# A change to a kernel

A Trainium2 kernel in Tile. Each change is traced through the code before it is run; then its result is given, and at the end why.

## The inputs

From the reference program:

~~~python
D_MODEL = 1024
BATCH = 1
SEQ = 512
DEPTH = 2
HEAD_DIM = 64
D_MIX = D_MODEL
N_MIXERS = 4
N_GROUP_HEADS = D_MIX // (N_MIXERS * HEAD_DIM)
QB = 128
NEG = -1e30
TINY = 1e-30
BIG = 1e9
RMS_EPS = 1e-6
SWA_HEADS = N_GROUP_HEADS
SWA_KV_HEADS = 2
SWA_WINDOW = 128
MLA_HEADS = N_GROUP_HEADS
MLA_Q_RANK = 3 * D_MODEL // 16
MLA_KV_RANK = D_MODEL // 8
MLA_NOPE = 64
MLA_ROPE = 32
MLA_V = 64
ROPE_THETA = 10000.0
NSA_HEADS = N_GROUP_HEADS
NSA_CMP_LEN = 32
NSA_CMP_STRIDE = 16
NSA_CMP_HIDDEN = 128
NSA_SEL_BLOCK = 64
NSA_TOPN = 16
NSA_WINDOW = 512
NSA_N_BRANCH = 3
MOBA_HEADS = N_GROUP_HEADS
MOBA_BLOCK = 256
MOBA_TOPK = 3
D_FF = 4 * D_MODEL
N_ALIBI = SWA_HEADS + NSA_HEADS + MOBA_HEADS
N_ADA = 6
SWA_COLS = (SWA_HEADS + 2 * SWA_KV_HEADS) * HEAD_DIM
MLA_COLS = MLA_Q_RANK + MLA_KV_RANK + MLA_ROPE
NSA_COLS = NSA_HEADS * HEAD_DIM + 2 * NSA_N_BRANCH * HEAD_DIM + NSA_N_BRANCH * NSA_HEADS
MOBA_COLS = 3 * MOBA_HEADS * HEAD_DIM
~~~

The reference program's inputs, by name, type and shape:

~~~text
x: float32 [1, 512, 1024]
c: float32 [1, 1024]
norm_mix_g: float32 [2, 1024]
norm_mlp_g: float32 [2, 1024]
w_ada: float32 [2, 1024, 6144]
b_ada: float32 [2, 6144]
w_in: float32 [2, 1024, 2284]
w_out: float32 [2, 1024, 1024]
swa_sinks: float32 [2, 4]
mla_q_norm_g: float32 [2, 192]
mla_kv_norm_g: float32 [2, 128]
mla_w_uq: float32 [2, 192, 384]
mla_w_ukv: float32 [2, 128, 512]
nsa_cmp_pos_k: float32 [2, 32, 64]
nsa_cmp_pos_v: float32 [2, 32, 64]
nsa_cmp_k_w1: float32 [2, 2048, 128]
nsa_cmp_k_w2: float32 [2, 128, 64]
nsa_cmp_v_w1: float32 [2, 2048, 128]
nsa_cmp_v_w2: float32 [2, 128, 64]
w_up: float32 [2, 1024, 4096]
w_down: float32 [2, 4096, 1024]
final_norm_g: float32 [1024]
~~~

## The kernel

This version passes the check below. Parts that the changes do not touch are left out, as marked.

~~~python
import math
from contextlib import ExitStack
import numpy as np
import concourse.bass as bass
import concourse.tile as tile
from concourse import mybir
from concourse._compat import with_exitstack
F32 = mybir.dt.float32
F32R = mybir.dt.float32r
AF = mybir.ActivationFunctionType
ALU = mybir.AluOpType
AX = mybir.AxisListType
PSUM = bass.MemoryType.PSUM
P = 128
S = 512
D = 1024
KT = D // P
DEPTH = 2
NQ = S // P
NEG = -1e30
TINY = 1e-30
EPS = 1e-6
BIGPOS = 3.0e38
VL = 103
OFF_NMIX, OFF_NMLP, OFF_BADA, OFF_QG, OFF_KVG, OFF_POS, OFF_SINK = 0, 8, 16, 64, 66, 67, 99
OFF_FIN = DEPTH * VL
OFF_C = OFF_FIN + 8
NV = OFF_C + 8
MLA_SCALE = 96 ** -0.5
GELU_K = math.sqrt(2.0 / math.pi)
def wbytes_views(raw, k, n):
    return raw[:, 0 : k * n].rearrange("p (k n) -> p k n", k=k)
class Weights:
    def __init__(self, nc, raw_pool, hl_pool, load_ahead, split_ahead):
        self.nc = nc
        self.raw_pool, self.hl_pool = raw_pool, hl_pool
        self.load_ahead, self.split_ahead = load_ahead, split_ahead
        self.src, self.raws, self.parts = [], {}, {}
        self.pool_lo = False
        self.other_pool = {}
        self.n_load = self.n_split = self.n_get = 0
    def add(self, ap, k, n, split=True, rows=P):
        self.src.append((ap, k, n, split, rows))
    def _load(self):
        i = self.n_load
        ap, k, n, split, rows = self.src[i]
        raw = self.raw_pool.tile([P, 1024], F32, tag="raw", name=f"raw{i}")
        v = wbytes_views(raw, k, n)
        self.nc.sync.dma_start(v[0:rows], ap)
        self.raws[i] = v
        self.n_load += 1
    def _split(self):
# ... lines 53 to 55 left out
        ap, k, n, split, rows = self.src[i]
        raw = self.raws.pop(i)
        if split:
            pool, nb = self.other_pool.get(i, (self.hl_pool, None))
            hi = pool.tile([P, 1024], F32R, tag="whi", name=f"whi{i}", bufs=nb)
            lo = pool.tile([P, 1024], F32R, tag="wlo", name=f"wlo{i}", bufs=nb)
# ... lines 62 to 70 left out
        self.n_split += 1
    def get(self):
        i = self.n_get
        self.n_get += 1
        while self.n_load < min(len(self.src), i + 1 + self.load_ahead):
            self._load()
        while self.n_split < min(len(self.src), i + 1 + self.split_ahead):
            self._split()
        return self.parts.pop(i)
@with_exitstack
def layer_stack(ctx: ExitStack, tc: tile.TileContext, a, out):
    nc = tc.nc
    cons = ctx.enter_context(tc.tile_pool(name="cons", bufs=1))
    rawp = ctx.enter_context(tc.tile_pool(name="rawp", bufs=4))
    hlp = ctx.enter_context(tc.tile_pool(name="hlp", bufs=4))
    hsp = ctx.enter_context(tc.tile_pool(name="hsp", bufs=16))
    smp = ctx.enter_context(tc.tile_pool(name="smp", bufs=2))
    wkp = ctx.enter_context(tc.tile_pool(name="wkp", bufs=2))
    psA = ctx.enter_context(tc.tile_pool(name="psA", bufs=3, space=PSUM))
    psS = ctx.enter_context(tc.tile_pool(name="psS", bufs=2, space=PSUM))
    psT = ctx.enter_context(tc.tile_pool(name="psT", bufs=2, space=PSUM))
    psO = ctx.enter_context(tc.tile_pool(name="psO", bufs=1, space=PSUM))
    def mmbank(name):
        return psA.tile([P, 512], F32, tag="mm", name=name)
    def tmp_tile(name):
        return wkp.tile([P, S], F32, tag="tmp", name=name, bufs=4)
    vecs = cons.tile([P, NV], F32, name="vecs")
    nc.sync.dma_start(vecs, a["vecs"])
    X = {}
    dram = ctx.enter_context(tc.tile_pool(name="dram", bufs=1, space=bass.MemoryType.DRAM))
    xsave = dram.tile([P, KT, S], F32, name="xsave")
    ident = cons.tile([P, P], F32, name="ident")
    ones = cons.tile([P, 1], F32, name="ones")
    nc.gpsimd.memset(ones, 1.0)
    mhalf = cons.tile([P, 8], F32, name="mhalf")
    nc.gpsimd.memset(mhalf, -0.5)
    cs = cons.tile([P, S], F32, name="cs")
    maskL = cons.tile([P, S], F32, name="maskL")
    cbias = cons.tile([P, 16, 32], F32, name="cbias")
    cmask = cons.tile([P, 4, 32], F32, name="cmask")
    bmask = cons.tile([P, 4], F32, name="bmask")
    csum = cons.tile([P, 32], F32, name="csum")
    nc.sync.dma_start(ident, a["ident"])
    def load_consts():
        nc.sync.dma_start(cs, a["cs"])
        nc.sync.dma_start(maskL, a["maskL"])
        nc.sync.dma_start(cbias, a["cbias"])
        nc.sync.dma_start(cmask, a["cmask"])
        nc.sync.dma_start(bmask, a["bmask"])
        nc.sync.dma_start(csum, a["csum"])
    cact = cons.tile([P, KT], F32, name="cact")
    cv = vecs[:, OFF_C : OFF_C + KT]
    ce = smp.tile([P, KT], F32, name="ce")
    nc.scalar.activation(ce, cv, AF.Exp, scale=-1.0)
# ... lines 125 to 127 left out
    cb = cons.tile([P, D], F32, name="cb")
    for half in range(2):
        ps = psA.tile([P, 512], F32, tag="mm", name="cbp")
# ... lines 131 to 137 left out
    mod = [cons.tile([P, 6, KT], F32, name=f"mod{l}") for l in range(DEPTH)]
    W = Weights(nc, rawp, hlp, 3, 3)
    def ada_cols(w, l, part, m):
        off = l * VL + OFF_BADA + 8 * part + m
        nc.vector.tensor_tensor_reduce(
            out=w, in0=w, in1=cb, scale=1.0, scalar=vecs[:, off : off + 1],
            op0=ALU.mult, op1=ALU.add, accum_out=mod[l][:, part, m : m + 1],
        )
    def ada_start(pool, m):
        raw = pool.tile([P, 2, 1024], F32, tag="ada0", name="ada0", bufs=4)
        nc.sync.dma_start(raw, a["wadaP"][m])
        for part in (1, 0):
            ada_cols(raw[:, part, :], 0, part, m)
# ... lines 151 to 153 left out
    last = {}
    def ada_step(n=1, after=None):
        for _ in range(n):
            i = ada_state["i"]
            if i >= len(ada_todo):
                return
            if ada_state["pool"] is None:
                raw = rawp.tile([P, 1024], F32, tag="raw", name="adaw")
            else:
                raw = ada_state["pool"].tile([P, 1024], F32, tag="adaw", name="adaw", bufs=2)
            nc.sync.dma_start(raw, a["wadaD"][i])
            if after is None:
                ada_cols(raw, *ada_todo[i])
            else:
                with tc.issue_after(after.ins):
                    ada_cols(raw, *ada_todo[i])
            ada_state["i"] += 1
    H2 = S // 2
    def cols(half):
        return slice(0, S) if half is None else slice(half * H2, half * H2 + H2)
    class Sums:
        def __init__(self):
            self.acc = wkp.tile([P, S], F32, tag="sqacc", name="sqacc", bufs=1)
            self.done = set()
        def add(self, k, half=None):
            for hv in (0, 1) if half is None else (half,):
                first = hv not in self.done
                self.done.add(hv)
            c = cols(half)
            if first:
                nc.scalar.activation(self.acc[:, c], X["x"][:, k, c], AF.Square)
            else:
                sq = tmp_tile("sq")
                nc.scalar.activation(sq[:, c], X["x"][:, k, c], AF.Square)
                nc.vector.tensor_tensor(self.acc[:, c], self.acc[:, c], sq[:, c], op=ALU.add)
    def rstd_cols(ps, n, scale_cols):
        v = smp.tile([P, 8], F32, tag="rsv", name="rsv")
        for c0, c1, sc in scale_cols:
            nc.vector.tensor_scalar(
                v[:, c0:c1], ps[:, c0:c1], sc, EPS, op0=ALU.mult, op1=ALU.add
            )
        r = smp.tile([P, 8], F32, tag="rs", name="rs")
        nc.gpsimd.tensor_tensor(r[:, 0:n], v[:, 0:n], mhalf[:, 0:n], op=ALU.pow)
        return r
    def bcast_cols(ps, r, c0, n):
        for j in range(n):
            nc.tensor.matmul(
                ps[:, j * P : (j + 1) * P],
                r[:, c0 + j : c0 + j + 1].to_broadcast([P, P]), ident,
                start=True, stop=True,
            )
    def sbank(name):
        return psS.tile([P, 512], F32, tag="sc", name=name)
    def norm_bcast(sums, half):
        ps = sbank("rsb")
        for j in range(2):
            js = slice(half * H2 + j * P, half * H2 + (j + 1) * P)
            nc.tensor.matmul(ps[:, 256 + j : 257 + j], sums.acc[:, js], ones, start=True, stop=True)
        r = rstd_cols(ps[:, 256:258], 2, [(0, 2, 1.0 / D)])
        bcast_cols(ps, r, 0, 2)
        return ps[:, 0:H2]
    def norm_cols(l, goff, psc):
        gs = smp.tile([P, KT], F32, tag="gs", name="gs")
        nc.vector.scalar_tensor_tensor(
            gs, mod[l][:, psc, :], 1.0, vecs[:, l * VL + goff : l * VL + goff + KT],
            op0=ALU.add, op1=ALU.mult,
        )
        return gs
    def norm_tile(hh, k, c, rsb, gk, shk):
        t = tmp_tile("ht")
        nc.vector.scalar_tensor_tensor(t[:, c], X["x"][:, k, c], gk, rsb, op0=ALU.mult, op1=ALU.mult)
        hi, lo = hh[k]
        nc.scalar.activation(hi[:, c], t[:, c], AF.Identity, bias=shk)
        nc.vector.scalar_tensor_tensor(
            lo[:, c], t[:, c], shk, hi[:, c].bitcast(F32), op0=ALU.add, op1=ALU.subtract
        )
    def h_tiles(pool, tag, bufs):
        return [
            tuple(pool.tile([P, S], F32R, tag=tag, name=f"h{x}", bufs=bufs) for x in ("hi", "lo"))
            for _ in range(KT)
        ]
    class Norm:
        def __init__(self, sums, l, goff, psh, psc, pool, tag, bufs):
            self.sums, self.l, self.psh = sums, l, psh
            self.mk = lambda: h_tiles(pool, tag, bufs)
            self.gs = lambda: norm_cols(l, goff, psc)
            self.hh = None
        def half(self, hv):
            rsb = norm_bcast(self.sums, hv)
            if self.hh is None:
                self.hh = self.mk()
                self.gcols = self.gs()
            for k in range(KT):
                norm_tile(
                    self.hh, k, cols(hv), rsb, self.gcols[:, k : k + 1],
                    mod[self.l][:, self.psh, k : k + 1],
                )
    def mm3(ps, w, h, k, first, last, c=slice(0, S)):
        wh, wl = w
        hh, hl = h
        nc.tensor.matmul(ps, wh[:, k, :], hh[:, c], start=first, stop=False)
        nc.tensor.matmul(ps, wh[:, k, :], hl[:, c], start=False, stop=False)
        nc.tensor.matmul(ps, wl[:, k, :], hh[:, c], start=False, stop=last)
    HEAD = 3
    def proj_head(hs, evacs, step=None):
        evacs, rest = evacs[:HEAD], evacs[HEAD:]
        ws = [W.get() for _ in evacs]
# ... lines 261 to 270 left out
        proj_T(hs, rest, step)
    def proj_T(hs, evacs, step=None):
        for f in evacs:
            w = W.get()
            ps = mmbank("pj")
            for k in range(KT):
                mm3(ps, w, hs[k], k, k == 0, k == KT - 1)
            f(ps)
            if step is not None:
                step()
    def proj_x(ks, l, part, sums, norm, save=False):
        def update(ps, m, half):
            c = cols(half)
            last["dve"] = nc.vector.scalar_tensor_tensor(
                X["x"][:, m, c], ps, mod[l][:, part, m : m + 1], X["x"][:, m, c], op0=ALU.mult, op1=ALU.add
            )
            if sums is not None:
                sums.add(m, half)
            if save and (half is None or half == 1):
                nc.sync.dma_start(xsave[:, m, :], X["x"][:, m, :])
        n_full = KT if sums is None else KT - HEAD
        for m in range(n_full):
# ... lines 293 to 296 left out
            update(ps, m, None)
            if part == 5 and l == 0:
                ada_step(1 + m % 2, last["dve"])
        if sums is None:
            return
        ws = [W.get() for _ in range(HEAD)]
        for half in range(2):
            for g in range(HEAD):
                ps = mmbank("px")[:, 0:H2]
                for i, k in enumerate(ks):
                    mm3(ps, ws[g], ks[k], k, i == 0, i == KT - 1, cols(half))
                update(ps, n_full + g, half)
            norm(half)
    def split(hi, lo, src, scale=None):
        nc.scalar.activation(hi, src, AF.Copy)
        last["dve"] = nc.vector.tensor_tensor(lo, src, hi.bitcast(F32), op=ALU.subtract)
    def attention_layer(l, n1, finish):
        vb = l * VL
        W.pool_lo = True
        wT = a["winT"]
        early = (5, 3, 4, 9, 8, 6) if l == 0 else (5, 3, 4, 9, 8)
        for i in early:
            W.add(wT[l, i], KT, P)
        for kv in range(2):
            for g in range(2):
                W.add(a["cw1"][l, kv, :, 8 * g : 8 * g + 8, :], 8, P, split=False)
        if l:
            W.add(wT[l, 6], KT, P)
        for k0, k1 in ((0, 3), (3, 6), (6, 8)):
            W.add(a["winA"][l, :, k0:k1, :], k1 - k0, 268)
        W.add(a["wuq"][l], 2, 512)
        W.add(a["wukv"][l], 1, 512)
        for i in (7, 12, 13, 10, 11):
            W.add(wT[l, i], KT, P)
        W.add(a["winB"][l, :, 0:4, :], 4, 256)
        W.add(a["winB"][l, :, 4:8, :], 4, 256)
        for i in (2, 0, 1):
            W.add(wT[l, i], KT, P)
        for m in range(8):
            W.add(a["wout"][l, m], KT, P)
        if l == 0:
            with tc.tile_pool(name="start", bufs=1) as pool:
                hs, pss = start(pool, 6)
            load_consts()
        else:
            hs = n1.hh
        with ExitStack() as es:
            qp = es.enter_context(tc.tile_pool(name=f"qp{l}", bufs=1))
            sp = es.enter_context(tc.tile_pool(name=f"sp{l}", bufs=2))
            o_tiles = [None] * 8
            def otile(i):
                if o_tiles[i] is None:
                    o_tiles[i] = qp.tile([P, S], F32, tag="o", name=f"o{i}", bufs=4)
                return o_tiles[i]
            def bias_tile(name, h0, n=2, w=512):
                t = qp.tile([P, n, w], F32, tag="bias", name=name, bufs=2)
                nc.sync.dma_start(t, a[name][:, h0 : h0 + n, :])
                return t
            def q_evac(dst, i):
                def f(ps):
                    for h in range(2):
                        q = qp.tile([P, S], F32R, tag="Q", name="q", bufs=6)
                        r, o = slice(64 * h, 64 * h + 64), slice(64 - 64 * h, 128 - 64 * h)
                        nc.scalar.activation(q[r], ps[r], AF.Copy, scale=0.125)
                        nc.vector.scalar_tensor_tensor(
                            q[o], ps[r], 0.125, q[r].bitcast(F32), op0=ALU.mult, op1=ALU.subtract
                        )
                        dst[2 * i + h] = q
                return f
            def k_evac(dst, i, dup_lo=False):
                def f(ps):
                    kl = None
                    for h in range(2):
                        kh = qp.tile([P, S], F32R, tag="KH", name="kh", bufs=6)
                        r, o = slice(64 * h, 64 * h + 64), slice(64 - 64 * h, 128 - 64 * h)
                        nc.scalar.activation(kh[r], ps[r], AF.Copy)
                        nc.scalar.activation(kh[o], ps[r], AF.Copy)
                        if kl is None or dup_lo:
                            kl = qp.tile([P, S], F32R, tag="KL", name="kl", bufs=4)
                        nc.vector.tensor_tensor(kl[r], ps[r], kh[r].bitcast(F32), op=ALU.subtract)
                        if dup_lo:
                            nc.vector.tensor_tensor(kl[o], ps[r], kh[r].bitcast(F32), op=ALU.subtract)
                        dst[2 * i + h] = (kh, kl)
                return f
            def v_evac(v, j, ps, nh):
                src = ps[:, 0 : 64 * nh].rearrange("p (h d) -> p h d", h=nh)
                nc.scalar.activation(v[:, j, :, 0, :], src, AF.Copy)
                nc.vector.tensor_tensor(
                    v[:, j, :, 1, :], src, v[:, j, :, 0, :].bitcast(F32), op=ALU.subtract
                )
            def proj_N(ncols, step, evac):
                ws = [W.get() for _ in range(-(-KT // step))]
                for j in range(NQ):
                    ps = mmbank("pn")
                    o = ps[:, 0:ncols]
                    for k in range(KT):
                        wh, wl = ws[k // step]
                        hh, hl = hs[k]
                        js = slice(j * P, (j + 1) * P)
                        kk = k % step
                        nc.tensor.matmul(o, hh[:, js], wh[:, kk, :], start=(k == 0), stop=False)
                        nc.tensor.matmul(o, hh[:, js], wl[:, kk, :], start=False, stop=False)
                        nc.tensor.matmul(o, hl[:, js], wh[:, kk, :], start=False, stop=(k == KT - 1))
                    evac(j, ps)
            pending = []
            def flush():
                for f in pending:
                    f()
                pending.clear()
            def normalise(e, r, n):
                if n >= 3 - l:
                    nc.vector.tensor_scalar_mul(e, e, r)
                else:
                    nc.scalar.activation(e, e, AF.Copy, scale=r)
            def softmax(scores, widths, biases, scale, init, post):
                nm = smp.tile([P, 4], F32, tag="nm", name="nm", bufs=4)
                den = smp.tile([P, 4], F32, tag="den", name="den", bufs=4)
                rc = smp.tile([P, 4], F32, tag="rc", name="rc", bufs=4)
                es_ = []
                for n in range(NQ):
                    w = widths[n]
                    ps = psS.tile([P, 512], F32, tag="sc", name="sc")
                    scores(n, ps[:, 0:w])
                    e = sp.tile([P, w], F32, tag=f"e{n}", name=f"e{n}")
                    nc.vector.tensor_tensor_reduce(
                        out=e, in0=ps[:, 0:w], in1=biases[n],
                        scale=(scale if isinstance(scale, float) else scale[:, n : n + 1]),
                        scalar=init, op0=ALU.add, op1=ALU.min, accum_out=nm[:, n : n + 1],
                    )
# ... lines 426 to 438 left out
                    else:
                        snk = post[1]
                        se = smp.tile([P, 1], F32, tag="se", name="se", bufs=4)
# ... lines 442 to 448 left out
            def pv(po, vsrc, p, banks, first, last):
                prods = []
                for bi, bank in enumerate(banks):
                    pt = psT.tile([P, 512], F32, tag="pt", name="pt")
# ... lines 453 to 463 left out
                    ph = sp.tile([P, wide], F32R, tag=f"ph{wide}", name=f"ph{bi}")[:, 0:c]
                    pl = sp.tile([P, wide], F32R, tag=f"pl{wide}", name=f"pl{bi}")[:, 0:c]
# ... lines 466 to 468 left out
                for i, (j, q0, ph, pl) in enumerate(prods):
# ... lines 470 to 476 left out
                    else:
                        nc.tensor.matmul(half, vh, pl, start=False, stop=False)
                        nc.tensor.matmul(full, vhl, ph, start=False, stop=end)
            def o_evac(po, mixer, h):
                ot = otile(2 * mixer + h // 2)
                r = slice(64 * (h % 2), 64 * (h % 2) + 64)
                tmp = tmp_tile("otmp")
                nc.scalar.activation(tmp[0:64], po[64:128], AF.Copy)
                nc.vector.tensor_tensor(ot[r], po[0:64], tmp[0:64], op=ALU.add)
# ... lines 486 to 491 left out
            def rel(t):
                return [t[:, 384 - P * n : 512] for n in range(NQ)]
            osplit = [None] * 8
            def o_done(i):
                hi = hsp.tile([P, S], F32R, tag="hs", name=f"ohi{i}")
                lo = hsp.tile([P, S], F32R, tag="hs", name=f"olo{i}")
                split(hi, lo, o_tiles[i])
                osplit[i] = (hi, lo)
            st = {}
            csq, kvq, ckvg = [], [], []
            cq = [
                (
                    qp.tile([P, S], F32R, tag="m", name=f"cqh{i}", bufs=8),
                    qp.tile([P, S], F32R, tag="m", name=f"cql{i}", bufs=8),
# ... lines 506 to 508 left out
            def cq_evac(i, rows):
                def f(ps):
                    g = vecs[0:rows, vb + OFF_QG + i : vb + OFF_QG + i + 1]
                    hi, lo = cq[i]
                    csq.append(qp.tile([P, S], F32, tag="o", name="csq", bufs=4))
                    nc.scalar.activation(csq[i][0:rows], ps[0:rows], AF.Square)
                    nc.scalar.activation(hi[0:rows], ps[0:rows], AF.Copy, scale=g)
                    nc.vector.scalar_tensor_tensor(
                        lo[0:rows], ps[0:rows], g, hi[0:rows].bitcast(F32),
                        op0=ALU.mult, op1=ALU.subtract,
                    )
                    if i == 1:
                        kr, krb = tmp_tile("kr"), tmp_tile("krb")
                        nc.vector.tensor_tensor(kr[64:96], ps[64:96], cs[64:96], op=ALU.mult)
                        nc.vector.tensor_tensor(krb[64:96], ps[96:128], cs[96:128], op=ALU.mult)
                        nc.vector.tensor_tensor(kr[64:96], kr[64:96], krb[64:96], op=ALU.add)
                        split(hi[64:96], lo[64:96], kr[64:96])
                return f
            def ckv_evac(ps):
                g = vecs[:, vb + OFF_KVG : vb + OFF_KVG + 1]
                kvq.append(qp.tile([P, S], F32, tag="o", name="kvq", bufs=4))
                ckvg.append(qp.tile([P, S], F32, tag="o", name="ckvg", bufs=4))
                nc.scalar.activation(kvq[0], ps, AF.Square)
                nc.scalar.activation(ckvg[0], ps, AF.Copy, scale=g)
            nq, nk = {}, {}
            cB = []
            def kcvc_evac(ps):
                for kv in range(2):
                    cB.append(qp.tile([P, 16, 32], F32, tag="m", name="cB", bufs=8))
# ... lines 538 to 550 left out
            if l == 0:
                evacs = [
                    ckv_evac, cq_evac(0, 128), cq_evac(1, 64), k_evac(nk, 0, dup_lo=True),
                    kcvc_evac, q_evac(nq, 0),
                ]
                for f, ps in zip(evacs[:3], pss):
                    f(ps)
            else:
                proj_head(hs, [ckv_evac, cq_evac(0, 128), cq_evac(1, 64)])
            mps = sbank("mlas")
            for j in range(NQ):
                js = slice(j * P, (j + 1) * P)
                nc.tensor.matmul(mps[:, j : j + 1], csq[0][:, js], ones, start=True, stop=False)
# ... lines 564 to 568 left out
            qsc = qp.tile([P, 4], F32, tag="qsc", name="qsc")
# ... lines 570 to 573 left out
            else:
                proj_T(hs, [k_evac(nk, 0, dup_lo=True), kcvc_evac])
            rkb = sbank("rkb")
            bcast_cols(rkb, mr, 4, NQ)
            ckh = qp.tile([P, S], F32R, tag="m", name="ckh", bufs=8)
            ckl = qp.tile([P, S], F32R, tag="m", name="ckl", bufs=8)
            nc.vector.tensor_tensor(ckvg[0], ckvg[0], rkb, op=ALU.mult)
            split(ckh, ckl, ckvg[0])
            krh, krl = cq[1]
            cw2 = qp.tile([P, 192], F32, tag="cw2", name="cw2")
            nc.sync.dma_start(cw2, a["cw2"][l])
            hps = psO.tile([P, 512], F32, tag="po", name="cmph")
            for kv in range(2):
                cw1 = [W.get()[0] for _ in range(2)]
                for g in range(4):
                    for j in range(4):
                        nc.tensor.matmul(
                            hps[32 * j : 32 * j + 32, kv * P : (kv + 1) * P],
                            cB[kv][:, 4 * g + j, :], cw1[g // 2][:, 4 * (g % 2) + j, :],
                            start=(g == 0), stop=(g == 3),
                        )
            hsb = tmp_tile("hsb")
            nc.scalar.activation(hsb[:, 0:256], hps[:, 0:256], AF.Copy)
            hps = psO.tile([P, 512], F32, tag="po", name="cmph2")
            for kv in range(2):
                nc.tensor.matmul(
                    hps[:, 32 * kv : 32 * kv + 32], hsb[:, kv * P : (kv + 1) * P], csum,
                    start=True, stop=True,
                )
            hx = qp.tile([P, 2, 31], F32, tag="hx", name="hx")
            hu = qp.tile([P, 2, 31], F32, tag="hu", name="hu")
            hv = hps[:, 0:64].rearrange("p (v c) -> p v c", v=2)[:, :, 0:31]
            nc.vector.tensor_copy(hx, hv)
            nc.vector.tensor_tensor(hu, hx, hx, op=ALU.mult)
            nc.vector.tensor_tensor(hu, hu, hx, op=ALU.mult)
            nc.vector.scalar_tensor_tensor(hu, hu, 0.044715, hx, op0=ALU.mult, op1=ALU.add)
            nc.scalar.activation(hu, hu, AF.Tanh, scale=GELU_K)
            nc.vector.tensor_scalar(hu, hu, 1.0, 0.5, op0=ALU.add, op1=ALU.mult)
            nc.vector.tensor_tensor(hx, hx, hu, op=ALU.mult)
            grep = qp.tile([P, 4, 32], F32, tag="grep", name="grep")
            nc.gpsimd.memset(grep, 0.0)
            nc.vector.tensor_copy(grep[:, :, 0:31], hx[:, 1:2, :].to_broadcast([P, 4, 31]))
            cps = psO.tile([P, 512], F32, tag="po", name="cmpkv")
            nc.tensor.matmul(cps[:, 0:31], cw2[:, 0:128], hx[:, 0, :], start=True, stop=True)
            nc.tensor.matmul(cps[:, 64:128], grep, cw2[:, 128:192], start=True, stop=True)
            kcs = []
            for part in range(2):
                t = qp.tile([P, S], F32R, tag="m", name="kc", bufs=8)
                nc.gpsimd.memset(t.bitcast(F32), 0.0)
                kcs.append(t)
            for c0, n in ((0, 3), (480, 1)):
                src = cps[:, 0:31].unsqueeze(1).to_broadcast([P, n, 31])
                hi, lo = (
                    t[:, c0 : c0 + 480].rearrange("p (h c) -> p h c", c=160)[:, :, 0:31]
                    if n > 1 else t[:, c0 : c0 + 31].unsqueeze(1)
                    for t in kcs
                )
                split(hi, lo, src)
            vcf = tmp_tile("vcf")[:, 0:256].rearrange("p (h d) -> p h d", h=4)
            nc.vector.tensor_tensor(
                vcf, cps[:, 64:128].unsqueeze(1).to_broadcast([P, 4, 64]),
                bmask.unsqueeze(2).to_broadcast([P, 4, 64]), op=ALU.mult,
            )
            if l:
                proj_T(hs, [q_evac(nq, 0)])
            VA = qp.tile([P, NQ, 4, 2, 64], F32R, tag="VA", name="VA")
            gates = qp.tile([P, NQ, 12], F32, tag="gates", name="gates")
            def va_evac(j, ps):
                v_evac(VA, j, ps, 4)
                nc.scalar.activation(gates[:, j, :], ps[:, 256:268], AF.Exp, scale=-1.0)
            proj_N(268, 3, va_evac)
            nc.vector.tensor_scalar_add(gates, gates, 1.0)
            nc.vector.reciprocal(gates, gates)
            wq, wkv = W.get(), W.get()
            VM = qp.tile([P, NQ, 4, 2, 64], F32R, tag="VB", name="VM")
            for j in range(NQ):
                ps = mmbank("mv")
                js = slice(j * P, (j + 1) * P)
                o = ps[:, 0:256]
                nc.tensor.matmul(o, ckh[:, js], wkv[0][:, 0, 256:512], start=True, stop=False)
                nc.tensor.matmul(o, ckh[:, js], wkv[1][:, 0, 256:512], start=False, stop=False)
                nc.tensor.matmul(o, ckl[:, js], wkv[0][:, 0, 256:512], start=False, stop=True)
                v_evac(VM, j, ps, 4)
            mlaq, mlak = {}, {}
            def mla_k(pair):
                ps = mmbank("mk")
                ms = slice(pair * P, (pair + 1) * P)
                nc.tensor.matmul(ps, wkv[0][:, 0, ms], ckh, start=True, stop=False)
                nc.tensor.matmul(ps, wkv[0][:, 0, ms], ckl, start=False, stop=False)
                nc.tensor.matmul(ps, wkv[1][:, 0, ms], ckh, start=False, stop=True)
                for hh in range(2):
                    h = 2 * pair + hh
                    kh = qp.tile([P, S], F32R, tag="KH", name="mkh", bufs=6)
                    kl = qp.tile([P, S], F32R, tag="KL", name="mkl", bufs=4)
                    r = slice(64 * hh, 64 * hh + 64)
                    nc.scalar.activation(kh[0:64], ps[r], AF.Copy)
                    nc.vector.tensor_tensor(kl[0:64], ps[r], kh[0:64].bitcast(F32), op=ALU.subtract)
                    nc.vector.tensor_copy(kh[64:96], krh[64:96].bitcast(F32))
                    nc.vector.tensor_copy(kl[64:96], krl[64:96].bitcast(F32))
                    mlak[h] = (kh, kl)
            def mla_q(h):
                ps = mmbank("mq")
                ms = slice(h * P, (h + 1) * P)
                for i, kr_ in enumerate((128, 64)):
                    ch, cl = cq[i]
                    nc.tensor.matmul(ps, wq[0][0:kr_, i, ms], ch[0:kr_], start=(i == 0), stop=False)
                    nc.tensor.matmul(ps, wq[0][0:kr_, i, ms], cl[0:kr_], start=False, stop=False)
                    nc.tensor.matmul(ps, wq[1][0:kr_, i, ms], ch[0:kr_], start=False, stop=(i == 1))
                f = tmp_tile("qf")
                f2 = tmp_tile("qf2")
                nc.scalar.activation(f[0:64], ps[0:64], AF.Copy)
                nc.vector.tensor_tensor(f[64:96], ps[64:96], cs[64:96], op=ALU.mult)
                nc.vector.tensor_tensor(f2[64:96], ps[96:128], cs[96:128], op=ALU.mult)
                nc.vector.tensor_tensor(f[64:96], f[64:96], f2[64:96], op=ALU.add)
                qh = qp.tile([P, S], F32R, tag="Q", name="mqh", bufs=6)
                ql = qp.tile([P, S], F32R, tag="Q", name="mql", bufs=6)
                split(qh[0:96], ql[0:96], f[0:96])
                mlaq[h] = (qh, ql)
            def mla_head(h):
                (qh, ql), (kh, kl) = mlaq[h], mlak[h]
                def scores(n, ps):
                    w = P * (n + 1)
                    qs = slice(n * P, n * P + P)
                    nc.tensor.matmul(ps, qh[0:96, qs], kh[0:96, 0:w], start=True, stop=False)
                    nc.tensor.matmul(ps, qh[0:96, qs], kl[0:96, 0:w], start=False, stop=False)
                    nc.tensor.matmul(ps, ql[0:96, qs], kh[0:96, 0:w], start=False, stop=True)
                p = softmax(scores, causal_w, rel(maskL), qsc, BIGPOS, None)
                flush()
                def tail():
                    po = psO.tile([P, 512], F32, tag="po", name="po")
                    pv(po, lambda j: (VM[:, j, h, :, :], VM[:, j, h, 0, :]), p, causal_banks, True, True)
                    o_evac(po, 1, h)
                    if h % 2:
                        o_done(2 + h // 2)
                pending.append(tail)
            mla_k(0)
            mla_q(0)
            mla_q(1)
            mla_head(0)
            ada_step(1, last["dve"])
            mla_k(1)
            mla_q(2)
            mla_head(1)
            ada_step(1, last["dve"])
            vc = qp.tile([P, 4, 2, 64], F32R, tag="m", name="vc", bufs=8)
            split(vc[:, :, 0, :], vc[:, :, 1, :], vcf)
            proj_T(hs, [q_evac(nq, 1)])
            mla_head(2)
            ada_step(1, last["dve"])
            mla_q(3)
            biasN = [bias_tile("biasN", 0), bias_tile("biasN", 2)]
            cst = psS.tile([P, 512], F32, tag="sc", name="csc")
            for h in range(4):
                for i, t in enumerate(kcs):
                    nc.tensor.matmul(
                        cst, t[:, h * P : (h + 1) * P], nq[h], start=(h == 0 and i == 0),
                        stop=(h == 3 and i == 1),
                    )
            css = tmp_tile("css")
            nc.scalar.activation(css, cst, AF.Copy)
            cps2 = psT.tile([P, 512], F32, tag="pt", name="cps2")
            for n in range(NQ):
                nc.tensor.transpose(
                    cps2[:, n * P : (n + 1) * P], css[:, n * P : (n + 1) * P], ident
                )
            ce_ = tmp_tile("ce_").rearrange("p (a c) -> p a c", c=32)
            cm = smp.tile([P, 16], F32, tag="cm", name="cm")
            nc.vector.tensor_tensor(ce_, cps2.rearrange("p (a c) -> p a c", c=32), cbias, op=ALU.add)
            nc.vector.tensor_reduce(cm, ce_, axis=AX.X, op=ALU.max)
            nc.vector.tensor_tensor(ce_, ce_, cm.unsqueeze(2).to_broadcast([P, 16, 32]), op=ALU.subtract)
            nc.scalar.activation(ce_, ce_, AF.Exp)
            c4 = ce_.rearrange("p (n h) c -> p n h c", h=4)
# ... lines 746 to 748 left out
            cd = smp.tile([P, 16], F32, tag="cd", name="cd")
# ... lines 750 to 757 left out
            pct = psT.tile([P, 512], F32, tag="pt", name="pct")
# ... lines 759 to 763 left out
            pch = qp.tile([P, S], F32R, tag="m", name="pch", bufs=8)
            pcl = qp.tile([P, S], F32R, tag="m", name="pcl", bufs=8)
# ... lines 766 to 771 left out
            def fill():
                if fills:
                    fills.pop(0)()
            def proj_VB():
                VB.append(qp.tile([P, NQ, 4, 2, 64], F32R, tag="VB", name="VB"))
                proj_N(256, 4, lambda j, ps: v_evac(VB[0], j, ps, 4))
            VB = []
# ... lines 779 to 784 left out
            for h in range(4):
                pos_ = {}
                for br in range(2):
                    kh, kl = nk[br]
                    r = slice(64 * (h % 2), 64 * (h % 2) + 64)
                    def scores(n, ps, kh=kh, kl=kl, r=r, h=h):
                        w = P * (n + 1)
                        qs = slice(n * P, n * P + P)
                        nc.tensor.matmul(ps, nq[h][:, qs], kh[:, 0:w], start=True, stop=False)
                        nc.tensor.matmul(ps, nq[h][r, qs], kl[r, 0:w], start=False, stop=True)
# ... lines 795 to 800 left out
                    def tail(h=h, br=br, p=p, pos_=pos_):
                        if br == 0:
                            pos_["po"] = psO.tile([P, 512], F32, tag="po", name="po")
# ... lines 804 to 819 left out
            for h in range(4):
                kh, kl = mk[h]
                r = slice(64 * (h % 2), 64 * (h % 2) + 64)
                def scores(n, ps, kh=kh, kl=kl, r=r, h=h):
                    w = P * (n + 1)
                    qs = slice(n * P, n * P + P)
                    nc.tensor.matmul(ps, mq[h][:, qs], kh[:, 0:w], start=True, stop=False)
                    nc.tensor.matmul(ps, mq[h][r, qs], kl[r, 0:w], start=False, stop=True)
                p = softmax(scores, causal_w, rel(biasM[h // 2][:, h % 2, :]), -1.0, BIGPOS, None)
                flush()
                def tail(h=h, p=p):
                    po = psO.tile([P, 512], F32, tag="po", name="po")
                    pv(po, lambda j: (VB[0][:, j, h, :, :], VB[0][:, j, h, 0, :]), p, causal_banks, True, True)
                    o_evac(po, 3, h)
                    if h % 2:
                        o_done(6 + h // 2)
# ... lines 836 to 840 left out
            nsink = smp.tile([P, 4], F32, tag="nsink", name="nsink")
# ... lines 842 to 847 left out
            for h in range(4):
# ... lines 849 to 852 left out
                def scores(n, ps, q=q, kh=kh, kl=kl, r=r):
                    k0 = P * max(n - 1, 0)
                    k1 = P * (n + 1)
                    qs = slice(n * P, n * P + P)
                    nc.tensor.matmul(ps, q[:, qs], kh[:, k0:k1], start=True, stop=False)
                    nc.tensor.matmul(ps, q[r, qs], kl[r, k0:k1], start=False, stop=True)
# ... lines 859 to 864 left out
                def tail(h=h, p=p, g=g):
                    po = psO.tile([P, 512], F32, tag="po", name="po")
                    pv(po, lambda j: (VA[:, j, g, :, :], VA[:, j, g, 0, :]), p, swa_banks, True, True)
                    o_evac(po, 0, h)
                    if h % 2:
                        o_done(h // 2)
# ... lines 871 to 875 left out
    def mlp_layer(l, ap_, hs, sums, norm):
        if True:
# ... lines 878 to 888 left out
            def up_evac(c, m):
                def f(ps):
                    r = ap_.tile([P, S], F32, tag="r", name="r", bufs=2)
                    t = ap_.tile([P, S], F32, tag="t", name="t", bufs=2)
                    if c % 2:
                        hi, lo = (
                            ap_.tile([P, S], F32R, tag="act", name=f"a{x}", bufs=16) for x in range(2)
                        )
                    else:
                        hi, lo = (hsp.tile([P, S], F32R, tag="hs", name=f"a{x}") for x in range(2))
                    nc.scalar.activation(r, ps, AF.Relu)
                    nc.vector.scalar_tensor_tensor(t, ps, 0.0, r, op0=ALU.max, op1=ALU.mult)
                    split(hi, lo, t)
                    acts[c, m] = (hi, lo)
# ... lines 903 to 910 left out
    def start(pool, n):
        X["x"] = pool.tile([P, KT, S], F32, name="x0")
# ... lines 913 to 917 left out
        rsb = psO.tile([P, 512], F32, tag="po", name="rsb0")
        ps = sbank("nsum")
# ... lines 920 to 925 left out
        hs = h_tiles(hsp, "hs", 16)
        pss = [mmbank("pj") for _ in range(min(n, 3))]
        pss += [psT.tile([P, 512], F32, tag="pt", name="pj") for _ in range(min(n, 5) - 3)]
        pss += [sbank("pj") for _ in range(n - 5)]
        W.other_pool.update({i: (pool, n - 4) for i in range(4, n)})
        ws = []
        gs = smp.tile([P, KT], F32, tag="gs", name="gs")
# ... lines 933 to 954 left out
        return hs, pss
    def final_half(sums, hv):
        rsb = norm_bcast(sums, hv)
        c = cols(hv)
        for k0 in range(0, KT, 2):
            y = tmp_tile("y").rearrange("p (k t) -> p k t", k=2)
            for k in (k0, k0 + 1):
                nc.vector.scalar_tensor_tensor(
                    y[:, k - k0, :], X["x"][:, k, c], vecs[:, OFF_FIN + k : OFF_FIN + k + 1], rsb,
                    op0=ALU.mult, op1=ALU.mult,
                )
            nc.sync.dma_start(out[:, k0 : k0 + 2, c], y)
    n1 = None
    for l in range(DEPTH):
        box = {}
        def finish(ks, l=l, box=box):
            box["ks"] = ks
        attention_layer(l, n1, finish)
        with tc.tile_pool(name=f"mlp{l}", bufs=1) as ap_:
            X["x"] = ap_.tile([P, KT, S], F32, name="x")
# ... lines 975 to 989 left out
def _shape_constants():
# ... lines 991 to 993 left out
    q = np.arange(P)[:, None]
    def table(width, slope, lo, hi):
        dist = q - (np.arange(width)[None, :] - (width - P))
        ok = (dist >= lo) & (dist < hi)
        return np.where(ok, -(f(slope) * dist.astype(f)), f(NEG)).astype(f)
# ... lines 999 to 1023 left out
def _ktiles(w):
    return w.reshape(-1, P, w.shape[1]).transpose(1, 0, 2)
def _layout(i):
# ... lines 1027 to 1031 left out
    def cols(t):
        return t.reshape(-1, P).T
# ... lines 1034 to 1055 left out
    tiles = [
        np.concatenate([hd[0], hd[2]]), np.concatenate([hd[1], hd[3]]), 256 + r(128),
        512 + r(128), np.concatenate([640 + r(64), 832 + r(32), 848 + r(16), 832 + r(16)]), 704 + r(128),
        864 + r(128), 992 + r(128), 1120 + r(128), np.concatenate([1248 + r(64), 1376 + r(64)]),
        1516 + r(128), 1644 + r(128), 1772 + r(128), 1900 + r(128),
    ]
# ... lines 1062 to 1065 left out
    def mk(wt):
        L, K, M = wt.shape
        return wt.reshape(L, K // P, P, M // P, P).transpose(0, 3, 2, 1, 4)
# ... lines 1069 to 1081 left out
def kernel(**inputs):
# ... lines 1083 to 1086 left out
    aps = {
        k: nc.dram_tensor(f"in_{k}", t.shape, F32, kind="ExternalInput").ap() for k, t in arrays.items()
    }
    out = nc.dram_tensor("out_t", (P, KT, S), F32, kind="ExternalOutput").ap()
# ... lines 1091 to 1096 left out
~~~

## The check

Each version is built for the chip and then run in the instruction-level simulator with its race detector on. The run must end, and the outputs must be finite and agree with the reference within bounds. A version can fail by a data race, a semaphore race, a deadlock, NaN or inf, wrong values, a read of memory that it has not written, or a refusal by the build. The simulator fills memory that was never written with NaN and refuses most reads of bytes that still belong to an earlier tile. Tile gives a tile its slot at its first write; tiles of one tag take their slots in the order in which the code first writes them, while other ready work may be reordered; a deadlock over slots is found when the kernel is built.

## Change 1, to the kernel above

~~~diff
--- before.py
+++ after.py
@@ -314,18 +314,19 @@
         vb = l * VL
         W.pool_lo = True
         wT = a["winT"]
-        early = (5, 3, 4, 9, 8, 6) if l == 0 else (5, 3, 4, 9, 8)
+        early = (5, 3, 4, 9, 8, 6) if l == 0 else (5, 3, 4, 9)
         for i in early:
             W.add(wT[l, i], KT, P)
-        for kv in range(2):
-            for g in range(2):
-                W.add(a["cw1"][l, kv, :, 8 * g : 8 * g + 8, :], 8, P, split=False)
-        if l:
-            W.add(wT[l, 6], KT, P)
         for k0, k1 in ((0, 3), (3, 6), (6, 8)):
             W.add(a["winA"][l, :, k0:k1, :], k1 - k0, 268)
         W.add(a["wuq"][l], 2, 512)
         W.add(a["wukv"][l], 1, 512)
+        if l:
+            W.add(wT[l, 8], KT, P)
+            W.add(wT[l, 6], KT, P)
+        for kv in range(2):
+            for g in range(2):
+                W.add(a["cw1"][l, kv, :, 8 * g : 8 * g + 8, :], 8, P, split=False)
         for i in (7, 12, 13, 10, 11):
             W.add(wT[l, i], KT, P)
         W.add(a["winB"][l, :, 0:4, :], 4, 256)
@@ -384,9 +385,10 @@
                 nc.vector.tensor_tensor(
                     v[:, j, :, 1, :], src, v[:, j, :, 0, :].bitcast(F32), op=ALU.subtract
                 )
-            def proj_N(ncols, step, evac):
-                ws = [W.get() for _ in range(-(-KT // step))]
-                for j in range(NQ):
+            def proj_N(ncols, step, evac, js_=range(NQ), ws=None):
+                if ws is None:
+                    ws = [W.get() for _ in range(-(-KT // step))]
+                for j in js_:
                     ps = mmbank("pn")
                     o = ps[:, 0:ncols]
                     for k in range(KT):
@@ -398,6 +400,7 @@
                         nc.tensor.matmul(o, hh[:, js], wl[:, kk, :], start=False, stop=False)
                         nc.tensor.matmul(o, hl[:, js], wh[:, kk, :], start=False, stop=(k == KT - 1))
                     evac(j, ps)
+                return ws
             pending = []
             def flush():
                 for f in pending:
@@ -572,7 +575,7 @@
                 for f, ps in zip(evacs[3:], pss[3:]):
                     f(ps)
             else:
-                proj_T(hs, [k_evac(nk, 0, dup_lo=True), kcvc_evac])
+                proj_T(hs, [k_evac(nk, 0, dup_lo=True)])
             rkb = sbank("rkb")
             bcast_cols(rkb, mr, 4, NQ)
             ckh = qp.tile([P, S], F32R, tag="m", name="ckh", bufs=8)
@@ -580,62 +583,6 @@
             nc.vector.tensor_tensor(ckvg[0], ckvg[0], rkb, op=ALU.mult)
             split(ckh, ckl, ckvg[0])
             krh, krl = cq[1]
-            cw2 = qp.tile([P, 192], F32, tag="cw2", name="cw2")
-            nc.sync.dma_start(cw2, a["cw2"][l])
-            hps = psO.tile([P, 512], F32, tag="po", name="cmph")
-            for kv in range(2):
-                cw1 = [W.get()[0] for _ in range(2)]
-                for g in range(4):
-                    for j in range(4):
-                        nc.tensor.matmul(
-                            hps[32 * j : 32 * j + 32, kv * P : (kv + 1) * P],
-                            cB[kv][:, 4 * g + j, :], cw1[g // 2][:, 4 * (g % 2) + j, :],
-                            start=(g == 0), stop=(g == 3),
-                        )
-            hsb = tmp_tile("hsb")
-            nc.scalar.activation(hsb[:, 0:256], hps[:, 0:256], AF.Copy)
-            hps = psO.tile([P, 512], F32, tag="po", name="cmph2")
-            for kv in range(2):
-                nc.tensor.matmul(
-                    hps[:, 32 * kv : 32 * kv + 32], hsb[:, kv * P : (kv + 1) * P], csum,
-                    start=True, stop=True,
-                )
-            hx = qp.tile([P, 2, 31], F32, tag="hx", name="hx")
-            hu = qp.tile([P, 2, 31], F32, tag="hu", name="hu")
-            hv = hps[:, 0:64].rearrange("p (v c) -> p v c", v=2)[:, :, 0:31]
-            nc.vector.tensor_copy(hx, hv)
-            nc.vector.tensor_tensor(hu, hx, hx, op=ALU.mult)
-            nc.vector.tensor_tensor(hu, hu, hx, op=ALU.mult)
-            nc.vector.scalar_tensor_tensor(hu, hu, 0.044715, hx, op0=ALU.mult, op1=ALU.add)
-            nc.scalar.activation(hu, hu, AF.Tanh, scale=GELU_K)
-            nc.vector.tensor_scalar(hu, hu, 1.0, 0.5, op0=ALU.add, op1=ALU.mult)
-            nc.vector.tensor_tensor(hx, hx, hu, op=ALU.mult)
-            grep = qp.tile([P, 4, 32], F32, tag="grep", name="grep")
-            nc.gpsimd.memset(grep, 0.0)
-            nc.vector.tensor_copy(grep[:, :, 0:31], hx[:, 1:2, :].to_broadcast([P, 4, 31]))
-            cps = psO.tile([P, 512], F32, tag="po", name="cmpkv")
-            nc.tensor.matmul(cps[:, 0:31], cw2[:, 0:128], hx[:, 0, :], start=True, stop=True)
-            nc.tensor.matmul(cps[:, 64:128], grep, cw2[:, 128:192], start=True, stop=True)
-            kcs = []
-            for part in range(2):
-                t = qp.tile([P, S], F32R, tag="m", name="kc", bufs=8)
-                nc.gpsimd.memset(t.bitcast(F32), 0.0)
-                kcs.append(t)
-            for c0, n in ((0, 3), (480, 1)):
-                src = cps[:, 0:31].unsqueeze(1).to_broadcast([P, n, 31])
-                hi, lo = (
-                    t[:, c0 : c0 + 480].rearrange("p (h c) -> p h c", c=160)[:, :, 0:31]
-                    if n > 1 else t[:, c0 : c0 + 31].unsqueeze(1)
-                    for t in kcs
-                )
-                split(hi, lo, src)
-            vcf = tmp_tile("vcf")[:, 0:256].rearrange("p (h d) -> p h d", h=4)
-            nc.vector.tensor_tensor(
-                vcf, cps[:, 64:128].unsqueeze(1).to_broadcast([P, 4, 64]),
-                bmask.unsqueeze(2).to_broadcast([P, 4, 64]), op=ALU.mult,
-            )
-            if l:
-                proj_T(hs, [q_evac(nq, 0)])
             VA = qp.tile([P, NQ, 4, 2, 64], F32R, tag="VA", name="VA")
             gates = qp.tile([P, NQ, 12], F32, tag="gates", name="gates")
             def va_evac(j, ps):
@@ -711,15 +658,73 @@
             mla_q(1)
             mla_head(0)
             ada_step(1, last["dve"])
+            if l:
+                proj_T(hs, [kcvc_evac])
+            mla_head(1)
+            ada_step(1, last["dve"])
+            if l:
+                proj_T(hs, [q_evac(nq, 0)])
+            cw2 = qp.tile([P, 192], F32, tag="cw2", name="cw2")
+            nc.sync.dma_start(cw2, a["cw2"][l])
+            hps = mmbank("cmph")
+            for kv in range(2):
+                cw1 = [W.get()[0] for _ in range(2)]
+                for g in range(4):
+                    for j in range(4):
+                        nc.tensor.matmul(
+                            hps[32 * j : 32 * j + 32, kv * P : (kv + 1) * P],
+                            cB[kv][:, 4 * g + j, :], cw1[g // 2][:, 4 * (g % 2) + j, :],
+                            start=(g == 0), stop=(g == 3),
+                        )
             mla_k(1)
             mla_q(2)
-            mla_head(1)
+            mla_head(2)
             ada_step(1, last["dve"])
+            hsb = tmp_tile("hsb")
+            nc.scalar.activation(hsb[:, 0:256], hps[:, 0:256], AF.Copy)
+            hps = mmbank("cmph2")
+            for kv in range(2):
+                nc.tensor.matmul(
+                    hps[:, 32 * kv : 32 * kv + 32], hsb[:, kv * P : (kv + 1) * P], csum,
+                    start=True, stop=True,
+                )
+            hx = qp.tile([P, 2, 31], F32, tag="hx", name="hx")
+            hu = qp.tile([P, 2, 31], F32, tag="hu", name="hu")
+            hv = hps[:, 0:64].rearrange("p (v c) -> p v c", v=2)[:, :, 0:31]
+            nc.vector.tensor_copy(hx, hv)
+            nc.vector.tensor_tensor(hu, hx, hx, op=ALU.mult)
+            nc.vector.tensor_tensor(hu, hu, hx, op=ALU.mult)
+            nc.vector.scalar_tensor_tensor(hu, hu, 0.044715, hx, op0=ALU.mult, op1=ALU.add)
+            nc.scalar.activation(hu, hu, AF.Tanh, scale=GELU_K)
+            nc.vector.tensor_scalar(hu, hu, 1.0, 0.5, op0=ALU.add, op1=ALU.mult)
+            nc.vector.tensor_tensor(hx, hx, hu, op=ALU.mult)
+            grep = qp.tile([P, 4, 32], F32, tag="grep", name="grep")
+            nc.gpsimd.memset(grep, 0.0)
+            nc.vector.tensor_copy(grep[:, :, 0:31], hx[:, 1:2, :].to_broadcast([P, 4, 31]))
+            cps = mmbank("cmpkv")
+            nc.tensor.matmul(cps[:, 0:31], cw2[:, 0:128], hx[:, 0, :], start=True, stop=True)
+            nc.tensor.matmul(cps[:, 64:128], grep, cw2[:, 128:192], start=True, stop=True)
+            kcs = []
+            for part in range(2):
+                t = qp.tile([P, S], F32R, tag="m", name="kc", bufs=8)
+                nc.gpsimd.memset(t.bitcast(F32), 0.0)
+                kcs.append(t)
+            for c0, n in ((0, 3), (480, 1)):
+                src = cps[:, 0:31].unsqueeze(1).to_broadcast([P, n, 31])
+                hi, lo = (
+                    t[:, c0 : c0 + 480].rearrange("p (h c) -> p h c", c=160)[:, :, 0:31]
+                    if n > 1 else t[:, c0 : c0 + 31].unsqueeze(1)
+                    for t in kcs
+                )
+                split(hi, lo, src)
+            vcf = tmp_tile("vcf")[:, 0:256].rearrange("p (h d) -> p h d", h=4)
+            nc.vector.tensor_tensor(
+                vcf, cps[:, 64:128].unsqueeze(1).to_broadcast([P, 4, 64]),
+                bmask.unsqueeze(2).to_broadcast([P, 4, 64]), op=ALU.mult,
+            )
             vc = qp.tile([P, 4, 2, 64], F32R, tag="m", name="vc", bufs=8)
             split(vc[:, :, 0, :], vc[:, :, 1, :], vcf)
             proj_T(hs, [q_evac(nq, 1)])
-            mla_head(2)
-            ada_step(1, last["dve"])
             mla_q(3)
             biasN = [bias_tile("biasN", 0), bias_tile("biasN", 2)]
             cst = psS.tile([P, 512], F32, tag="sc", name="csc")
~~~

### Trace

1. The hunks, in order.
 - Weight list: layer 1's `early` loses tile 8. The winA, wuq and wukv entries move before tiles 8 and 6 (layer 1) and the four `cw1`. This affects tags `raw`, `whi` and `wlo`.
 - `proj_N`: new arguments `js_` and `ws`, and a `return ws`.
 - Layer 1's first `proj_T` drops `kcvc_evac`.
 - The compression block leaves its old place before `VA`, along with layer 1's `q_evac(nq, 0)`.
 - The block returns among the MLA heads. `cmph`, `cmph2` and `cmpkv` move from tag `po` to `mm`. `mla_head(1)` now precedes `mla_k(1)`, and `mla_head(2)` precedes the query projection 1.

2. Does each `W.get` still fetch its own weight?
 - Layer 0 list: 5,3,4,9,8,6 (0-5), winA (6-8), wuq 9, wukv 10, cw1 11-14, tile 7 at 15. Gets: `start` takes six (its body is left out), `proj_N(268, 3, ...)` takes 3, `wq, wkv` take 2, cmph takes 4, then `q_evac(nq, 1)` takes tile 7. These agree.
 - Layer 1 list: 5,3,4,9, winA x3, wuq, wukv, 8, 6, cw1 x4, 7. Gets: `proj_head` 3, `k_evac` 1, winA 3, wq and wkv, `kcvc_evac` 8, `q_evac(nq, 0)` 6, cw1 4, then 7. These agree as well.

3. `proj_N` without arguments has `ws is None`, so it gets its weights as before. `js_=range(NQ)` gives j = 0..3. Its callers ignore the returned list, so the hunk leaves the computation alone.

4. Are names ready before reading?
 - `mla_head(1)` reads `mlaq[1]` from `mla_q(1)` and `mlak[1]` from `mla_k(0)`, whose pair 0 writes heads 0 and 1.
 - `mla_head(2)` follows `mla_k(1)` and `mla_q(2)`.
 - cmph reads `cB`, filled by `kcvc_evac` in the initial evacs (layer 0) or in `proj_T(hs, [kcvc_evac])` before it (layer 1).
 - `nq`, `kcs` and `vc` are written before the `csc` matmuls and the NSA heads.
 - `VA`, `VM` and the gates read none of the moved results.

5. In `start`, the look-ahead at the sixth get reaches index 8. Those entries were unsplit cw1; now they are winA and ask for `whi`/`wlo`.
 - Indices 0-3 fill the four hlp slots, and 4 and 5 go to the `start` pool through `other_pool`. Can 6-8 block start's own matmuls?
 - Their tiles come after 0-5 in code, and they wait only for releases of 0-3. Those releases need 0-5 and the h tiles, not 6-8.
 - Raw tiles 6-8 hold three of four `raw` slots; raw 0-5 are first written earlier and leave once split.
 - No further weight load is needed until a get after start. Other ready work may pass the waiting splits, so there is no cycle.

6. `whi`/`wlo` with wq held until `mla_q(3)`.
 - Layer 0: after the last cw1 get (index 14), splits reach 17. Live are wq and wkv, plus 15 and 16; 17 waits for wkv, released at `mla_k(1)`, which needs none of 15-17. Tile 7 is 15 and already has a slot.
 - Layer 1: wq, wkv, 8 and 6 fill four slots. Tile 7 takes a slot freed by 8 or 6, and those projections precede it. The next two again need only 6's and wkv's release. Slots come from a free pool, so wq being older does not hold tile 7 back.

7. `raw`, with ada loads in the same tag (the initial `ada_state` is left out; the case of pool None is taken).
 - How unsplit weights are kept is left out; take the harder case that they hold `raw`. After wkv's get in layer 0, loads reach 13, so three cw1 hold three slots.
 - The ada loads after heads 0 and 1 share the fourth. Their `ada_cols` follow `last["dve"]`. Could that be a split stuck for an `hs` slot?
 - `o_done(2)` is called by head 1's tail, flushed only inside `mla_head(2)`. At the first two steps the visible last setter is `mla_q(1)`'s split in layer 0; neither head needs cw1. The fourth cw1 load therefore gets its slot.
 - The third ada step comes after head 2, when it may follow the `o_done(2)` split. That split waits for `hs`, whose 16 slots the h tiles fill. By then every cw1 has been got and its matmuls written, so the ada holds one slot and three remain for the later loads. If the later ada steps do not hold these too, they are enough one after another to finish the projections and free `hs`.

8. Tags in `qp`.
 - `m` (8): cq 4, ckh, ckl, cB 2 fill it in either layer. The two `kc` tiles take slots of cB, ended by cmph. `vc` takes one of ckh or ckl, ended by `mla_k(1)`. All these releases are earlier in code.
 - `Q` (6), layer 1: MLA heads 0 and 1 make 4, nq 0-1 make 6. `mla_q(2)` needs head 0's two, `q_evac(nq, 1)` head 1's two, `mla_q(3)` head 2's two; each head's scores already stand before.
 - `KH` (6): nk 2 plus MLA 4. `KL` (4): nk 2 plus heads 0 and 1; `mla_k(1)` reuses theirs after both heads. This is looser than before.

9. PSUM. `mm` has three banks.
 - `cmph` stays live across `mla_k(1)` and `mla_q(2)`, which use the other two banks in turn. It ends at the `hsb` copy. `cmph2` ends at `tensor_copy(hx, hv)`, and `cmpkv` at the kcs splits and `vcf`, before any allocation that needs it. Tag `po` now serves only the tails, so a pending tail cannot be caught behind cmph.
 - Zero regions: the Trainium skill's PSUM page says a `first_mm` clears the bank over the written quadrants. For each j the four g are on quadrant j; kv=1's g=0 clears only after kv=0's four are issued, and matmuls complete in program order. Data of kv=0 stays. Different j lie in different quadrants, which the page calls independent.
 - Readers of these banks are ACT and DVE, with the dependencies Tile makes.

10. Operands and first writes. The moved lines keep their shapes: `hsb[:, 0:256]` is written before its slices are read; `grep` is memset before 31 of 32 columns are overwritten; the `kc` tiles are memset whole. `cps[:, 0:31]` and `cps[:, 64:128]` are exactly what is read. `csum` and `bmask` come from `load_consts`. `vcf` lives only until the `vc` split, so `tmp` pressure falls. No SBUF tile grows.

11. No fault follows from the printed lines. The riskiest new access is the shared `raw` ring between cw1 and the ada loads, closed by `o_done(2)` being flushed no sooner than `mla_head(2)`, after the cw1 gets. Next is winA's early split in `start`, closed by its waiting only on tiles 0-3. What remains is the unseen bodies of `start`, `_split` and the later ada steps. The forecast is a pass.

Verdict before the run: it passes the check (chance of passing: 80 in 100).

### Result

The version passed the check.

## Why change 1 passed

A near version deadlocked:

~~~text
DeadlockException: Deadlock detected!
Tile whi10_573 (needed by I-575, InstActivation from kernel.py::63) is waiting for a slot of tag 'whi' of pool 'hlp' (bufs=4); all of that tag's slots are held by whi6_263, whi7_279, whi8_295, whi9_567.
Tile biasM_1746 (needed by I-1747, InstDMACopy from kernel.py::353) is waiting for a slot of tag 'bias' of pool 'qp0' (bufs=2); all of that tag's slots are held by biasN_1154, biasN_1156.
Tile kc_1087 (needed by I-1088, InstMemset from kernel.py::708) is waiting for a slot of tag 'm' of pool 'qp0' (bufs=8); all of that tag's slots are held by cB_537, cB_539, ckh_560, ckl_561, cqh0_482, cqh1_484, cql0_483, cql1_485.
[cut]
~~~

From that version to this one (the hunks that bear on the fault; one other is left out):

~~~diff
--- before.py
+++ after.py
@@ -315,13 +315,14 @@
         W.pool_lo = True
         wT = a["winT"]
-        early = (5, 3, 4, 9, 8, 6) if l == 0 else (5, 3, 4, 9, 8)
+        early = (5, 3, 4, 9, 8, 6) if l == 0 else (5, 3, 4, 9)
         for i in early:
             W.add(wT[l, i], KT, P)
+        for k0, k1 in ((0, 3), (3, 6), (6, 8)):
+            W.add(a["winA"][l, :, k0:k1, :], k1 - k0, 268)
         W.add(a["wuq"][l], 2, 512)
         W.add(a["wukv"][l], 1, 512)
         if l:
+            W.add(wT[l, 8], KT, P)
             W.add(wT[l, 6], KT, P)
-        for k0, k1 in ((0, 3), (3, 6), (6, 8)):
-            W.add(a["winA"][l, :, k0:k1, :], k1 - k0, 268)
         for kv in range(2):
             for g in range(2):
@@ -583,4 +584,12 @@
             split(ckh, ckl, ckvg[0])
             krh, krl = cq[1]
+            VA = qp.tile([P, NQ, 4, 2, 64], F32R, tag="VA", name="VA")
+            gates = qp.tile([P, NQ, 12], F32, tag="gates", name="gates")
+            def va_evac(j, ps):
+                v_evac(VA, j, ps, 4)
+                nc.scalar.activation(gates[:, j, :], ps[:, 256:268], AF.Exp, scale=-1.0)
+            proj_N(268, 3, va_evac)
+            nc.vector.tensor_scalar_add(gates, gates, 1.0)
+            nc.vector.reciprocal(gates, gates)
             wq, wkv = W.get(), W.get()
             VM = qp.tile([P, NQ, 4, 2, 64], F32R, tag="VB", name="VM")
@@ -648,19 +657,12 @@
             mla_q(0)
             mla_q(1)
+            mla_head(0)
+            ada_step(1, last["dve"])
+            if l:
+                proj_T(hs, [kcvc_evac])
+            mla_head(1)
+            ada_step(1, last["dve"])
             if l:
                 proj_T(hs, [q_evac(nq, 0)])
-            mla_head(0)
-            ada_step(1, last["dve"])
-            VA = qp.tile([P, NQ, 4, 2, 64], F32R, tag="VA", name="VA")
-            gates = qp.tile([P, NQ, 12], F32, tag="gates", name="gates")
-            def va_evac(j, ps):
-                v_evac(VA, j, ps, 4)
-                nc.scalar.activation(gates[:, j, :], ps[:, 256:268], AF.Exp, scale=-1.0)
-            wsA = proj_N(268, 3, va_evac, (0, 1))
-            mla_head(1)
-            ada_step(1, last["dve"])
-            proj_N(268, 3, va_evac, (2, 3), wsA)
-            nc.vector.tensor_scalar_add(gates, gates, 1.0)
-            nc.vector.reciprocal(gates, gates)
             cw2 = qp.tile([P, 192], F32, tag="cw2", name="cw2")
             nc.sync.dma_start(cw2, a["cw2"][l])
~~~

Riskiest is the `hlp` ring of four `whi`/`wlo` slots, because `wq` lives until `mla_q(3)` and `wkv` until `mla_k(1)`, while `proj_N(268, 3, va_evac)` needs three `winA` weights together. The passing list puts `winA` before `wuq` and `wukv`. In layer 0, indices 6-8 and `wuq` 9 fill the ring. `wukv` 10 takes a slot that `proj_N` frees, because all four j finish before `wq, wkv = W.get(), W.get()`. Later weights need only the two slots that `wq` and `wkv` leave.

The near version listed `wuq` 6 and `wukv` 7 first, so `winA` was 8-10, and ran `proj_N` after `mla_head(0)`. Its message shows this: `whi10_573` waits while `whi6_263`, `whi7_279`, `whi8_295` and `whi9_567` hold all slots. The k = 6, 7 matmuls of every `pn` bank need index 10. `mla_k(1)`, which would free `wkv`, comes later in code, and its `mk` bank queues behind the unfinished `pn` banks in tag `mm`. That link is likely, as the printed message does not name it. The waits of `kc_1087` and `biasM_1746` are likely consequences.

The deciding rule, from the code and the Tile slot order: a slot must not wait on a release that itself waits for the slot's own waiter.

On a chip. No chip run of this version is shown, and a pass in the simulator leaves that open.

The trace in hindsight. The forecast was right. Step 6, with step 5's count of `winA` in `start`, decided it: `wq` and `wkv` keep two `hlp` slots and the later weights fit in the other two. The trace never tested the three `winA` weights against those two long-lived ones, which is what the near version broke on; step 11 ranked the `raw` ring first.

Step 9 is false where it says "Tag `po` now serves only the tails": `start` also writes `rsb0` in that tag. This is harmless.

Step 7 rested on the left-out initial `ada_state` and the left-out `_split`, and step 5 on the left-out body of `start`. The pass settles, for build and simulator, the doubts over `raw`, over the early `winA` splits and over `cmph` in `mm`.

To carry over. When a change reorders a weight stream that shares a small slot ring, count the weights that one projection holds together plus the long-lived ones got before it, and check that no needed release itself waits for the waiter.
